# A change to a kernel

A Trainium2 kernel in raw Bass. Each change is traced through the code before it is run; then its result is given, and at the end why.

## The inputs

From the reference program:

~~~python
D_MODEL = 1024
BATCH = 1
SEQ = 256
DEPTH = 1
DEC_BATCH = 8
DEC_SEQ = 4
PAST_LEN = 256
PAGE_SIZE = 128
HEAD_DIM = 64
H_A = 8
HKV_A = 1
G_A = H_A // HKV_A
H_IDX = 8
D_IDX = 64
TOPK_A_MAX = 256
H_B = 8
HKV_B = 2
G_B = H_B // HKV_B
MOBA_BLOCK = 256
TOPK_B = 3
D_FF = 2752
ROPE_THETA = 10000.0
EPS = 1e-6
Q_BLOCK = 128
W_QA = H_A * HEAD_DIM
W_KA = HKV_A * HEAD_DIM
W_VA = HKV_A * HEAD_DIM
W_QI = H_IDX * D_IDX
W_KI = D_IDX
W_WI = H_IDX
W_QB = H_B * HEAD_DIM
W_KB = HKV_B * HEAD_DIM
W_VB = HKV_B * HEAD_DIM
N_IN = W_QA + W_KA + W_VA + W_QI + W_KI + W_WI + W_QB + W_KB + W_VB + 2 * D_MODEL
kernel_name = "hybrid_dsa_moba_macaron_step"
_drawn_inputs = setup_inputs
def setup_inputs(seed: int = 0) -> dict:
    key = jax.random.key(seed)
    ks = jax.random.split(key, 32)
    n_pages = PAST_LEN // PAGE_SIZE
    n_used = DEC_BATCH * n_pages
    n_pool = n_used + n_used // 4
    def nrm(k, shape, scale=1.0):
        return jax.random.normal(k, shape, jnp.float32) * scale
    def gain(k, shape):
        return 1.0 + 0.01 * jax.random.normal(k, shape, jnp.float32)
    page_table = jax.random.permutation(ks[7], n_pool)[:n_used].reshape(DEC_BATCH, n_pages).astype(jnp.int32)
    return {
        "x_prompt": nrm(ks[0], (BATCH, SEQ, D_MODEL)),
        "x_sample": nrm(ks[1], (DEC_BATCH, DEC_SEQ, D_MODEL)),
        "cache_k_a": nrm(ks[2], (DEPTH, n_pool, PAGE_SIZE, HKV_A, HEAD_DIM)),
        "cache_v_a": nrm(ks[3], (DEPTH, n_pool, PAGE_SIZE, HKV_A, HEAD_DIM)),
        "cache_kidx_a": nrm(ks[4], (DEPTH, n_pool, PAGE_SIZE, D_IDX)),
        "cache_k_b": nrm(ks[5], (DEPTH, n_pool, PAGE_SIZE, HKV_B, HEAD_DIM)),
        "cache_v_b": nrm(ks[6], (DEPTH, n_pool, PAGE_SIZE, HKV_B, HEAD_DIM)),
        "page_table": page_table,
        "ffn1_norm": gain(ks[8], (DEPTH, D_MODEL)),
        "ffn1_w_in": nrm(ks[9], (DEPTH, D_MODEL, 2 * D_FF), D_MODEL ** -0.5),
        "ffn1_w_out": nrm(ks[10], (DEPTH, D_FF, D_MODEL), D_FF ** -0.5),
        "mix_norm": gain(ks[11], (DEPTH, D_MODEL)),
        "w_in": nrm(ks[12], (DEPTH, D_MODEL, N_IN), D_MODEL ** -0.5),
        "q_norm_a": gain(ks[13], (DEPTH, HEAD_DIM)),
        "k_norm_a": gain(ks[14], (DEPTH, HEAD_DIM)),
        "q_norm_b": gain(ks[15], (DEPTH, HEAD_DIM)),
        "k_norm_b": gain(ks[16], (DEPTH, HEAD_DIM)),
        "gate_bias": nrm(ks[17], (DEPTH, 2 * D_MODEL), 0.01),
        "w_up_a": nrm(ks[18], (DEPTH, H_A * HEAD_DIM, D_MODEL), (H_A * HEAD_DIM) ** -0.5),
        "w_up_b": nrm(ks[19], (DEPTH, H_B * HEAD_DIM, D_MODEL), (H_B * HEAD_DIM) ** -0.5),
        "w_out": nrm(ks[20], (DEPTH, D_MODEL, D_MODEL), D_MODEL ** -0.5),
        "ffn2_norm": gain(ks[21], (DEPTH, D_MODEL)),
        "ffn2_w_in": nrm(ks[22], (DEPTH, D_MODEL, 2 * D_FF), D_MODEL ** -0.5),
        "ffn2_w_out": nrm(ks[23], (DEPTH, D_FF, D_MODEL), D_FF ** -0.5),
    }
def setup_inputs(seed=0):
    import zlib
    import numpy as np
    out = dict(_drawn_inputs(seed))
    spreads = {}
    factors = {'ffn1_norm': 7.722,
     'mix_norm': 4.898,
     'q_norm_a': 52.953,
     'k_norm_a': 32.371,
     'q_norm_b': 56.998,
     'k_norm_b': 22.032,
     'gate_bias': 64.0,
     'ffn2_norm': 42.088}
    for name, (base, spread) in spreads.items():
        noise = np.random.default_rng([zlib.crc32(name.encode()), seed]).standard_normal(out[name].shape)
        drawn = base * np.exp(spread * noise) if base else spread * noise
        out[name] = __import__('jax').numpy.asarray(drawn.astype(out[name].dtype))
    for name, factor in factors.items():
        out[name] = (out[name] * factor).astype(out[name].dtype)
    return out
~~~

## The kernel

This version passes the check below. Parts that the changes do not touch are left out, as marked.

~~~python
from contextlib import ExitStack
import numpy as np
import concourse.bass as bass
from concourse import mybir
F32 = mybir.dt.float32
F32R = mybir.dt.float32r
BF16 = mybir.dt.bfloat16
I32 = mybir.dt.int32
ALU = mybir.AluOpType
ACT = mybir.ActivationFunctionType
AX = mybir.AxisListType.X
P = 128
EPS = 1e-6
# ... lines 14 to 17 left out
NP_TOK, N_SEQ, N_NEW = 256, 8, 4
NS_TOK = N_SEQ * N_NEW
N = NP_TOK + NS_TOK
PAST = 256
PAGE = 128
NPG = PAST // PAGE
HD = 64
HEADS = 8
TOPK_PROMPT = NP_TOK // 4
TOPK_SAMPLE = (PAST + N_NEW) // 4
NK_S = PAST + NS_TOK
D = 1024
KB = D // P
DFF = 2752
FB = -(-DFF // P)
FTAIL = DFF - (FB - 1) * P
NR, NU = 6, 4
AHEAD = NU
C_ID, C_BLK, C_ONE = 0, P, 2 * P
# ... lines 37 to 39 left out
C_EXP = C_MASKS + NK_S
# ... lines 41 to 44 left out
IDX, MOBA, DSA = 0, 1, 2
def head_of(kind, block, half):
    return block + 4 * half if kind == MOBA else 2 * block + half
def shape_constants():
    c = np.zeros((P, C_ALL), np.float32)
    half = HD // 2
# ... lines 51 to 70 left out
    for kind in (MOBA, DSA):
# ... lines 72 to 75 left out
def weight_plan():
    units, first = [], {}
    def ffn(f):
        first[f"G{f}"] = len(units)
        w = f"ffn{f}_w_in"
        gate = lambda p: (KB, P, [(0, P, 0, KB, 0, P, w, 0, P * p)])
# ... lines 82 to 109 left out
        units.append((KB, sum(w for w, _ in cols), [(0, P, 0, KB, sum(w for w, _ in cols[:i]), w, "w_in", 0, at)
                                                    for i, (w, at) in enumerate(cols)]))
# ... lines 112 to 132 left out
def packed_weights(weights):
    units, _ = weight_plan()
    out = np.zeros((len(units), P, KB, P), np.float32)
    for v, (_, _, pieces) in enumerate(units):
# ... lines 137 to 147 left out
T_VB, T_VA, T_WI, T_ALL = 0, 2 * HD, 3 * HD, 3 * HD + HEADS
# ... lines 149 to 154 left out
N_STEPS = 24
STEPS_OF_SLOT = {11 + i: [2 * i, 2 * i + 1] for i in range(4)} | {16 + 2 * i: [8 + 2 * i, 9 + 2 * i] for i in range(8)}
TOK_SLOT, SCORE_SLOT = 10, 15
ROT_DELAY = 2
N_ROOTS = 2
POWER_SLOT, EXPAND_SLOT = {13: MOBA, 17: DSA}, {17: MOBA, 21: DSA}
HALF_HD = HD // 2
SEARCH_SLOT, SEARCH_STEPS = 15, 2
def step_kind(m):
    kind, a = divmod(m, 8)
# ... lines 165 to 170 stand in the diff
    return g, i == {1: 3, 0: 1, 2: 1}[form]
def build(nc, a, o):
    units, first = weight_plan()
    ctx = ExitStack()
    with ctx:
        sems = {}
        def sem(name):
            sems[name] = ctx.enter_context(nc.semaphore(name))
            return sems[name]
# ... lines 180 to 187 left out
        def new(name, shape, dt=F32):
            return sb(name, shape, dt)[0]
        raw = new("raw", [P, NR, KB, P])
        whi = new("whi", [P, NU, KB, P], F32R)
        wlo = new("wlo", [P, NU, KB, P], F32R)
        xg = new("xg", [P, GAIN_PAD + KB * N])
        gains = xg[:, 0:GAIN_PAD]
        x = xg[:, GAIN_PAD:GAIN_PAD + KB * N].rearrange("p (k n) -> p k n", k=KB)
        nhi = new("nhi", [P, KB, N], F32R)
        nlo = new("nlo", [P, KB, N], F32R)
# ... lines 198 to 212 left out
        masksb, _ = sb("masksb", [NS_TOK, NK_S], BF16, at=blk(43))
        expb, _ = sb("expb", [NS_TOK, 2 * P], BF16, at=blk(43) + 2 * NK_S)
# ... lines 215 to 218 left out
        va_pg = new("va_pg", [P, N_SEQ * NPG, HD])
        vb_pg = new("vb_pg", [P, N_SEQ * NPG, P])
        cst = new("cst", [P, C_ALL])
        ptab = new("ptab", [1, N_SEQ * NPG], I32)
        tmp = new("tmp", [P, 2, 1, N])
        act_tmp = new("act_tmp", [P, 2, 1, N])
        rms, ssq = act_tmp[:, 0, 0, :], act_tmp[:, 1, 0, :]
        rstd = new("rstd", [P, N])
# ... lines 227 to 233 stand in the diff
        qz = new("qz", [P, 3, 2 * P])
        acc1 = new("acc1", [P, 2 * P])
        acc0 = new("acc0", [P, P])
        acc_s = new("acc_s", [NS_TOK, NK_S])
        best = new("best", [P, 8])
        sel_s = new("sel_s", [NS_TOK, NK_S], BF16)
        nmax = new("nmax", [P, 4 * N_STEPS])
        rsum = new("rsum", [P, 4 * N_STEPS])
        rinv = new("rinv", [P, 4 * N_STEPS])
        qms = new("qms", [P, 2, 3 * HEADS])
        rq = new("rq", [P, 2, 3 * HEADS])
        rq_neg = new("rq_neg", [P, 2, 2 * HEADS])
        rsel = new("rsel", [P, 2, HEADS])
        rcol = new("rcol", [P, 2, 2])
        wi_p = new("wi_p", [P, 2, HEADS])
        wsel = new("wsel", [P, 2, HEADS])
        wcol = new("wcol", [P, 2])
        wexp = new("wexp", [P, 2, NS_TOK])
        assert here[0] <= nc.sbuf_usable_end, (here, nc.sbuf_usable_end)
        ps = [ctx.enter_context(nc.psum_tensor(f"ps{i}", [P, 512], F32)) for i in range(8)]
        zloc = ([qi[:, i, :] for i in range(4)] + [kv[:, i, :] for i in (0, 2, 3, 4)]
                + [qb[:, i, :] for i in range(4)] + [qa[:, i, :] for i in range(4)])
        KT_OF = {IDX: 0, MOBA: 1, DSA: 2}
        Q_OF = {IDX: qi, MOBA: qb, DSA: qa}
        K_OF = {IDX: kv[:, 1, :], MOBA: kv[:, 2, :], DSA: kv[:, 0, :]}
        c_ = lambda at, n, rows_=P: cst[0:rows_, at:at + n]
        raw_in = [sem(f"raw_in{i}") for i in range(NR)]
        (first_in, second_in, consts_in, ptab_in, pages_in, out_done) = [sem(s) for s in
            "first_in second_in consts_in ptab_in pages_in out_done".split()]
        x_in = [sem(f"x_in{i}") for i in range(len(X_PARTS))]
        scaled_gains, masks_ready, warm_ready = [sem(s) for s in "scaled_gains masks_ready warm_ready".split()]
        (squares_ready, ms_done, root_ready, n_hi, n_lo) = [sem(s) for s in
            "squares_ready ms_done root_ready n_hi n_lo".split()]
        w_hi, w_lo, unit_done = [sem(s) for s in "w_hi w_lo unit_done".split()]
        first_hi, first_lo, x_squared, sq_sum, sq_left = [sem(s) for s in
            "first_hi first_lo x_squared sq_sum sq_left".split()]
        (gate_scaled, silu_done, pair_free, prod_ready, h_hi, h_lo, down_evac) = [sem(s) for s in
            "gate_scaled silu_done pair_free prod_ready h_hi h_lo down_evac".split()]
        (z_ready, zsq_ready, zg_ready, zms_done, zroot_ready, zrstd_ready) = [sem(s) for s in
# ... lines 273 to 287 stand in the diff
        dve_chain, pool_chain = [sem(s) for s in "dve_chain pool_chain".split()]
        LOOP_UNITS, LOOP_PAIRS = 12, 6
        KEYS_AFTER = 17
        SWAP_AFTER = 10
# ... lines 292 to 296 left out
        FIRST_HALF = KB // 2
        PAGE_DMAS = 16 * 7 * N_SEQ * NPG
# ... lines 299 to 310 left out
        def x_part(k):
            return next(i for i, (a_, b_) in enumerate(X_PARTS) if a_ <= k < b_)
        def index_among(u, those):
            return those.index(u)
        def sample_columns(ap, kind, s):
            order = "p (b s m t) -> p s m b t" if kind == MOBA else "p (b m s t) -> p s m b t"
            return ap.rearrange(order, b=N_SEQ, m=4, s=2, t=N_NEW)[:, s]
# ... lines 318 to 321 left out
        Q_BANK = {MOBA: 5, DSA: 4}
        index_probs = lambda m: (probs, probsT)[m // 2 % 2][:, m % 2, :]
        def q_scales(m):
            kind, form, i = step_kind(m)
            if form == 2:
                return rcol[:, kind - 1, i:i + 1]
            half, blocks, _ = step_heads(form, i)
            c0 = form * HEADS + head_of(kind, blocks[0], half)
            step = head_of(kind, 1, 0) - head_of(kind, 0, 0)
            return rq_neg[:, kind - 1, c0:c0 + step * (len(blocks) - 1) + 1:step]
        def prompt_mask(kind, form):
            return ((c_(C_CAUSAL, 2 * P) if kind == MOBA else acc1[:]) if form == 1
                    else (c_(C_CAUSAL + P, P) if kind == MOBA else acc0[:]))
        def out_views(t, bank, kind, form):
            if form < 2:
# ... lines 337 to 343 stand in the diff
            def load_x(i):
                k0, k1 = token_columns(i)
                sp.dma_start(xg[:, k0:k1], a["gains_x"][:, k0:k1]).then_inc(x_in[i], 16)
            def load(v, it=None):
# ... lines 348 to 352 left out
                src = a["weights"][v] if it is None else a["weights"][bass.ds(v + at, 1)].rearrange("u p k c -> (u p) k c")
                if v == 0:
                    half = slice(0, FIRST_HALF)
                    sp.dma_start(raw[:, 0, half, :], src[:, half, :]).then_inc(first_in, 16)
                    sp.dma_start(raw[:, 1, half, :], a["weights"][1][:, half, :]).then_inc(second_in, 16)
                    half = slice(FIRST_HALF, KB)
                    sp.dma_start(raw[:, 0, half, :], src[:, half, :]).then_inc(raw_in[0], 16)
                    load_x(2)
                elif v == 1:
                    half = slice(FIRST_HALF, KB)
                    sp.dma_start(raw[:, 1, half, :], src[:, half, :]).then_inc(raw_in[1], 16)
                    load_x(3)
                else:
                    sp.dma_start(raw[:, v % NR, 0:nk, :], src[:, 0:nk, :]).then_inc(raw_in[v % NR], 16)
# ... lines 367 to 378 left out
            for f in (1, 2):
# ... lines 380 to 392 left out
                if f == 1:
                    for v in range(first["P"], first["G2"]):
# ... lines 395 to 397 left out
                        if v - first["P"] == KEYS_AFTER:
                            sp.wait_ge(z_final, index_among(U_KAI, ROTATED) + 1)
                            for half in range(2):
                                sp.dma_start(kv[half * HD:(half + 1) * HD, 1, :], kv[HD:P, 0, :]).then_inc(keys_apart, 16)
# ... lines 402 to 414 left out
        def _(pool):
            pool_ops = [0]
            def squares(r, ready, base):
                n = pool_ops[0]
                for k in range(KB + 1):
                    if k < KB:
# ... lines 421 to 423 left out
                        dst = sq_block[k % 2] if k else ssq
                        nc.gpsimd.tensor_tensor(dst, x[:, k, :], x[:, k, :], ALU.mult).then_inc(pool_chain, 1)
                    if k >= 2:
                        pool.wait_ge(pool_chain, n + 2 * k - 2)
                        ins = nc.gpsimd.tensor_tensor(ssq, ssq, sq_block[(k - 1) % 2], ALU.add)
                        ins.then_inc(*((pool_chain, 1) if k < KB else (squares_ready, 1)))
# ... lines 430 to 438 left out
            with pool.Fori(0, N_SEQ * NPG) as i:
                page = pool.value_load(ptab[0:1, bass.ds(i, 1)], min_val=0, max_val=n_pool - 1)
                at = bass.ds(i, 1)
                for name, dst in (("cache_kidx_a", kt_pages[0:HD, 0, at, :]), ("cache_kidx_a", kt_pages[HD:P, 0, at, :]),
# ... lines 443 to 445 left out
                    nc.gpsimd.dma_start(dst, a[name][bass.ds(page, 1), :, :].rearrange("o p d -> p o d"))\
                        .then_inc(pages_in, 16)
            squares(1, down_evac, DOWN_FREE)
            def sample_queries(kind):
# ... lines 450 to 452 left out
                for s in range(2):
                    half = slice(s * HD, (s + 1) * HD)
                    dst = sample_columns(qz[half, kind, :], kind, s)
                    src = Q_OF[kind][half, :, NP_TOK:N].rearrange("p m (b t) -> p m b t", t=N_NEW)
                    nc.gpsimd.tensor_copy(dst, src).then_inc(qz_ready, 1)
                    pool.wait_ge(qz_ready, 2 * kind + s + 1)
            for u in range(U_END):
                if u - ROT_DELAY in ROTATED:
# ... lines 461 to 464 left out
                    nc.gpsimd.tensor_tensor(z, z, c_(C_COS, N), ALU.mult).then_inc(rot_cos, 1)
# ... lines 466 to 468 left out
                    if normed_u:
# ... lines 470 to 473 left out
                        nc.gpsimd.tensor_tensor(z[0:r], z[0:r], roots[0:r, n % N_ROOTS, :], ALU.mult).then_inc(z_final, 1)
# ... lines 475 to 477 left out
                if u in POWER_SLOT:
                    k = POWER_SLOT[u] - 1
                    pool.wait_ge(qms_ready, k + 1)
                    if k == 0:
                        pool.wait_ge(minus_half, 1)
# ... lines 483 to 493 stand in the diff
            for i in range(2):
                k0, k1 = token_columns(i)
                act.dma_start(xg[:, k0:k1], a["gains_x"][:, k0:k1]).then_inc(x_in[i], 16)
            def split_hi(v, it=0):
# ... lines 498 to 501 left out
                nc.scalar.activation(whi[:, v % NU, 0:nk, 0:w], raw[:, v % NR, 0:nk, 0:w], ACT.Copy)\
                    .then_inc(w_hi, 1)
            def first_split_hi(v, half):
                act.wait_ge(raw_in[v] if half else (first_in, second_in)[v], 16)
                ks = slice(half * FIRST_HALF, (half + 1) * FIRST_HALF)
                nc.scalar.activation(whi[:, v, ks, :], raw[:, v, ks, :], ACT.Copy).then_inc(w_hi if half else first_hi, 1)
# ... lines 508 to 518 left out
            def norm_hi(r, k, it=0):
                if r == 0:
                    act.wait_ge(x_in[x_part(k)], 16)
                elif r == 1:
# ... lines 523 to 525 left out
                at = slice(k, k + 1) if isinstance(it, int) else bass.ds(4 * it + k, 1)
                g = slice(KB * r + k, KB * r + k + 1) if isinstance(it, int) else bass.ds(4 * it + KB * r + k, 1)
                nc.scalar.activation(nhi[:, at, :], x[:, at, :], ACT.Copy, scale=gains[:, g]).then_inc(n_hi, 1)
            preload(ACT.Copy)
# ... lines 530 to 542 left out
            def pair(f, p, it=0):
# ... lines 544 to 568 left out
                nc.scalar.activation(hhi[0:w, at, :], tmp[0:w, p % 2, :, :], ACT.Copy).then_inc(h_hi, 1)
# ... lines 570 to 587 left out
            def evict(m):
                n = m - 8
                act.wait_ge(probsT_done, n + 1)
                if n >= 2:
                    act.wait_ge(pv_done, n - 1)
                else:
                    act.wait_ge(score_ps, 2)
                if step_kind(m)[1] == 2:
                    nc.scalar.activation(probsT[:, n % 2, 0:256], ps[2 + n % 2][:, 0:256], ACT.Copy)
                    nc.scalar.activation(probsT[0:NS_TOK, n % 2, 256:384], ps[2 + n % 2][0:NS_TOK, 256:384],
                                         ACT.Copy).then_inc(probsT_ready, 1)
                else:
                    nc.scalar.activation(probsT[:, n % 2, :], ps[2 + n % 2][:, :], ACT.Copy).then_inc(probsT_ready, 1)
            def attend(m):
                kind, form, i = step_kind(m)
                nh, w = {1: (2, 2 * P), 0: (4, P), 2: (1, NK_S)}[form]
                if m >= 10:
                    act.wait_ge(probsT_done, m - 9)
                elif m >= 4:
                    act.wait_ge(idx_acc, m - 3)
                act.wait_ge(logits_done, m + 1)
                if kind == IDX:
                    nc.scalar.activation(index_probs(m)[:, 0:nh * w], ps[m % 2][:, 0:nh * w], ACT.Relu).then_inc(soft_done, 1)
                else:
                    act.wait_ge(max_done, m - 7)
                    for h in range(nh):
                        ins = nc.scalar.activation(probs[:, m % 2, h * w:(h + 1) * w],
                                                       ps[m % 2][:, 0:w] if form == 2 else probs[:, m % 2, h * w:(h + 1) * w],
                                                       ACT.Exp, bias=nmax[:, 4 * m + h:4 * m + h + 1],
# ... lines 617 to 627 stand in the diff
                    ins.then_inc(out_hi, 1)
            for u in range(U_END):
                for m in STEPS_OF_SLOT.get(u, []):
                    if m >= 10:
                        evict(m - 2)
                for m in STEPS_OF_SLOT.get(u, []):
                    attend(m)
                if u == TOK_SLOT:
                    for t in range(3):
                        r = P if t < 2 else NS_TOK
                        act.wait_ge(tok_T, t + 1)
# ... lines 639 to 645 stand in the diff
                if u - 1 in NORMED:
                    i = index_among(u - 1, NORMED)
                    act.wait_ge(zms_done, i + 1)
                    if i >= N_ROOTS:
# ... lines 650 to 653 left out
                if u in SCALED:
# ... lines 655 to 662 left out
                    nc.scalar.activation(z[0:r], z[0:r], ACT.Copy, scale=gains[0:r, GAIN_OF[u]:GAIN_OF[u] + 1]).then_inc(zg_ready, 1)
# ... lines 664 to 666 left out
            vu = first["U"]
            def gate(j):
                for b in (j, 8 + j):
                    act.wait_ge(z_ready, U_GATE + b + 1)
# ... lines 671 to 678 stand in the diff
            for j in range(8):
                split_hi(vu + j + AHEAD)
                act.wait_ge(m_scaled, j + 1)
                nc.scalar.activation(mhi[:, j, :], tmp[:, j % 2, 0, :], ACT.Copy).then_inc(m_hi, 1)
                if j < 4:
                    gate(j + 4)
# ... lines 685 to 694 left out
        def _(dve):
            chained = [0]
            def link(ins):
                chained[0] += 1
                ins.then_inc(dve_chain, 1)
# ... lines 700 to 705 left out
            def first_split_lo(v, half):
                if half:
# ... lines 708 to 710 left out
                ks = slice(half * FIRST_HALF, (half + 1) * FIRST_HALF)
                nc.vector.tensor_tensor(wlo[:, v, ks, :], raw[:, v, ks, :], whi[:, v, ks, :].bitcast(F32),
                                        ALU.subtract).then_inc(w_lo if half else first_lo, 1)
# ... lines 714 to 718 left out
            def norm_lo(r, k, it=0):
# ... lines 720 to 722 left out
                nc.vector.scalar_tensor_tensor(nlo[:, at, :], x[:, at, :], gains[:, g], nhi[:, at, :].bitcast(F32),
                                               ALU.mult, ALU.subtract).then_inc(n_lo, 1)
# ... lines 725 to 736 left out
            for c in (40, 42):
                nc.vector.tensor_scalar(gains[:, c:c + 1], gains[:, c:c + 1], HD ** -0.5, None, ALU.mult).then_inc(scaled_gains, 1)
# ... lines 739 to 747 left out
            def pair(f, p, it=0):
                v = first[f"G{f}"] + 2 * p + 1
                gp = (f - 1) * FB + p
                bank, up_bank, w, up = ps[2 * (p % 3)], ps[2 * (p % 3) + 1], P, slice(0, P)
# ... lines 752 to 765 left out
                nc.vector.tensor_tensor(act_tmp[0:w, p % 2, 0, :], bank[0:w, 0:N], rstd[0:w, :],
                                        ALU.mult).then_inc(gate_scaled, 1)
                if gp >= 2:
                    dve.wait_ge(h_lo, gp - 1 + LOOP_PAIRS * it)
                nc.vector.tensor_tensor(tmp[0:w, p % 2, 0, :], up_bank[up, 0:N], rstd[up, :],
                                        ALU.mult).then_inc(pair_free, 1)
# ... lines 772 to 775 left out
                nc.vector.tensor_tensor(tmp[0:w, p % 2, 0, :], act_tmp[0:w, p % 2, 0, :], tmp[0:w, p % 2, 0, :],
                                        ALU.mult).then_inc(prod_ready, 1)
# ... lines 778 to 781 left out
                dst = hlo[:, at, :] if p < FB - 1 else hhi[FTAIL:2 * FTAIL, at, :]
# ... lines 783 to 792 left out
            def down_turn(f, it, q0=0):
                v0 = first[f"D{f}"] + 6 * q0
                for j in range(LOOP_UNITS):
                    q, i = divmod(j, 6)
                    if i >= 4:
# ... lines 798 to 801 left out
                        bank = ps[(6, 4)[q % 2] + m]
# ... lines 803 to 812 left out
            nc.vector.tensor_copy(masksb[:], c_(C_MASKS, NK_S, NS_TOK)).then_inc(masks_ready, 1)
            nc.vector.tensor_copy(expb[:], c_(C_EXP, 2 * P, NS_TOK)).then_inc(masks_ready, 1)
# ... lines 815 to 830 left out
            def attend(m):
                if 8 <= m < N_STEPS:
                    kind, form, i = step_kind(m)
                    nh, w = {1: (2, 2 * P), 0: (4, P), 2: (1, NK_S)}[form]
# ... lines 835 to 838 left out
                    if form == 2:
                        link(nc.vector.tensor_reduce(nmax[:, 4 * m:4 * m + 1], ps[m % 2][:, 0:w], AX, ALU.max, negate=True))
                        nc.vector.tensor_tensor(nmax[:, 4 * m:4 * m + 1], nmax[:, 4 * m:4 * m + 1], q_scales(m), ALU.mult)\
                            .then_inc(max_done, 1)
                    else:
                        if kind == DSA and i == 0:
# ... lines 845 to 847 left out
                        for h in range(nh):
                            ins = nc.vector.tensor_tensor_reduce(
                                probs[:, m % 2, h * w:(h + 1) * w], ps[m % 2][:, h * w:(h + 1) * w], prompt_mask(kind, form),
                                q_scales(m)[:, h:h + 1], 3.0e38, ALU.add, ALU.min, nmax[:, 4 * m + h:4 * m + h + 1])
                        ins.then_inc(max_done, 1)
                if m == 8:
                    dve.wait_ge(score_ps, 2)
                    nc.vector.tensor_tensor(acc_s[:], ps[3][0:NS_TOK, 0:NK_S], c_(C_MASKS, NK_S, NS_TOK), ALU.add)\
                        .then_inc(score_ready, 1)
                    dve.wait_ge(score_ready, 1)
            def attend_late(m):
                if m < 6:
                    kind, form, i = step_kind(m)
                    half, blocks, w = step_heads(form, i)
                    acc = acc1 if form == 1 else acc0
                    mask = c_(C_CAUSAL, 2 * P) if form == 1 else c_(C_CAUSAL + P, P)
                    dve.wait_ge(soft_done, m + 1)
                    for j, b in enumerate(blocks):
                        h = 2 * b + half
                        ins = nc.vector.scalar_tensor_tensor(
                            acc[:], index_probs(m)[:, j * w:(j + 1) * w], wi_p[:, form, h:h + 1],
                            mask if i == 0 and j == 0 else acc[:], ALU.mult, ALU.add)
                        if j == len(blocks) - 1:
                            ins.then_inc(idx_acc, 1)
                            dve.wait_ge(idx_acc, m + 1)
                        else:
                            link(ins)
                if 8 <= m < N_STEPS:
# ... lines 876 to 886 stand in the diff
                    kind, form, _ = step_kind(m)
                    dve.wait_ge(out_hi, g + 1)
                    if g == 3:
                        dve.wait_ge(z_final, len(ROTATED))
                    lo_t, hi_t = (blo, bhi) if kind == MOBA else (alo, ahi)
                    for (dst, src), (hi, _) in zip(out_views(lo_t, ps[5 - g % 2], kind, form),
                                                   out_views(hi_t, ps[5 - g % 2], kind, form)):
                        ins = nc.vector.tensor_tensor(dst, src, hi.bitcast(F32), ALU.subtract)
                    ins.then_inc(out_lo, 1)
# ... lines 896 to 899 left out
            for u in range(U_END):
                if u - 1 in EXPAND_SLOT:
                    kind = EXPAND_SLOT[u - 1]
                    dve.wait_ge(rq_ps, kind)
                    hs = c_(C_HSEL, HEADS).unsqueeze(1).to_broadcast([P, 2, HEADS])
                    expanded = ps[Q_BANK[kind]][:, 4 * HEADS:6 * HEADS].rearrange("p (g h) -> p g h", g=2)
                    link(nc.vector.tensor_tensor(rsel[:], expanded, hs, ALU.mult))
                    nc.vector.tensor_reduce(rcol[:, kind - 1, :], rsel[:], AX, ALU.add).then_inc(rcol_ready, 1)
                for m in STEPS_OF_SLOT.get(u, []):
# ... lines 909 to 912 left out
                late = [m for m in STEPS_OF_SLOT.get(u, []) if m < 8]
                for m in STEPS_OF_SLOT.get(u, []):
# ... lines 915 to 919 left out
                if u in POWER_SLOT:
                    kind = POWER_SLOT[u]
                    dve.wait_ge(zms_done, len(NORMED) + 4 * kind)
                    for r, c0, c1 in ((P, 0, 2 * HEADS), (NS_TOK, 2 * HEADS, 3 * HEADS)):
                        ins = nc.vector.tensor_scalar(qms[0:r, kind - 1, c0:c1], ps[Q_BANK[kind]][0:r, c0:c1], EPS, None, ALU.add)
                    ins.then_inc(qms_ready, 1)
                dve.wait_ge(unit_done, vp + u + 1)
                bank = ps[z_bank(u)]
                if u < U_GATE:
                    w = units[vp + u][1]
                    nc.vector.tensor_tensor(zloc[u][0:w], bank[0:w, 0:N], rstd[0:w, :], ALU.mult).then_inc(z_ready, 1)
                else:
                    nc.vector.tensor_tensor(gates[:, u - U_GATE, :], bank[:, 0:N], rstd[:], ALU.mult).then_inc(z_ready, 1)
                if u:
                    split_lo(vp + u + AHEAD)
# ... lines 935 to 941 stand in the diff
                    nc.vector.tensor_tensor(rot_tmp[:, i % 2, :], rot_tmp[:, i % 2, :], c_(C_SIN, N), ALU.mult).then_inc(rot_ready, 1)
                for m in late:
                    attend_late(m)
                if u - 1 == U_KAI:
                    key_inverse_rms(U_KAI)
                if u == TOK_SLOT:
                    dve.wait_ge(tok_ready, 3)
                    nc.vector.tensor_scalar(wi_p[:], tok[:, 0:2, T_WI:T_ALL], HEADS ** -0.5, HD ** -0.5,
                                            ALU.mult, ALU.mult).then_inc(wi_ready, 1)
                    dve.wait_ge(wi_ready, 1)
                    dve.wait_ge(wexp_ps, 1)
                    hs = c_(C_HSEL, HEADS).unsqueeze(1).to_broadcast([P, 2, HEADS])
                    link(nc.vector.tensor_tensor(wsel[:], ps[3][:, 0:2 * HEADS].rearrange("p (g h) -> p g h", g=2), hs, ALU.mult))
                    link(nc.vector.tensor_reduce(wcol[:], wsel[:], AX, ALU.add))
                    link(nc.vector.tensor_scalar(wcol[:], wcol[:], HEADS ** -0.5, HD ** -0.5, ALU.mult, ALU.mult))
                    for g in range(2):
                        nc.vector.tensor_scalar(wexp[:, g, :], c_(C_EXPT + g * NS_TOK, NS_TOK), wcol[:, g:g + 1], None,
                                                ALU.mult).then_inc(wexp_ready, 1)
# ... lines 960 to 962 left out
                nc.vector.tensor_tensor(mlo[:, j, :], tmp[:, j % 2, 0, :], mhi[:, j, :].bitcast(F32), ALU.subtract).then_inc(m_lo, 1)
            def gate_b(j):
                dve.wait_ge(sig_ready, 2 * j + 2)
                dve.wait_ge(up_b_done, j + 1)
# ... lines 967 to 974 stand in the diff
                dve.wait_ge(unit_done, vu + j + 1)
                nc.vector.tensor_tensor(gates[:, j, :], gates[:, j, :], ps[UP_A_BANK[j % 4]][:, 0:N],
                                        ALU.mult).then_inc(a_gated, 1)
                dve.wait_ge(a_gated, j + 1)
# ... lines 979 to 983 left out
                if 4 <= j + 1 < 8:
                    gate_b(j + 1)
# ... lines 986 to 1000 left out
        def _(pe):
            def unit(v, out, xs, it=0, kl=None, start=True, stop=True, x_sem=None, x_base=0, done=None):
# ... lines 1003 to 1008 left out
                for i, k in enumerate(ks):
# ... lines 1010 to 1017 left out
                    ins = nc.tensor.matmul(out[0:w, 0:N], l, hi, start=False, stop=stop and done is not False and i == len(ks) - 1)
                if done is not False:
                    ins.then_inc(unit_done if done is None else done, 1)
            def tail_block(v, out):
                last = units[v][0] - 1
# ... lines 1023 to 1025 left out
            ident = c_(C_ID, P)
# ... lines 1027 to 1084 left out
            def logits(m):
                kind, form, i = step_kind(m)
                banks = (ps[0], ps[1])
                if 0 < m <= 8 or m in (16, 24):
                    pe.wait_ge(soft_done, m)
                elif m:
                    pe.wait_ge(max_done, m - 8)
                if m == 0:
                    pe.wait_ge(tok_ready, 3)
                if i == 0 and form == 1:
                    pe.wait_ge(z_final, index_among({IDX: U_KAI, MOBA: U_QB + 3, DSA: U_QA + 3}[kind], ROTATED) + 1)
# ... lines 1096 to 1107 left out
                if form == 2:
                    for g in range(2):
                        bank = banks[g]
                        if kind != IDX:
                            nc.tensor.matmul(bank[:, 0:NK_S], expb[:, g * P:(g + 1) * P],
                                             masksb[:] if kind == MOBA else sel_s[:], start=True, stop=False)
                        for b in range(4):
                            s = 4 * g + b
                            nc.tensor.matmul(bank[32 * b:32 * b + 32, 0:PAST], qz[:, kind, 32 * s:32 * s + 32],
                                             kt[:, KT_OF[kind], s, :], start=kind == IDX, stop=kind == IDX)
                        nc.tensor.matmul(bank[:, PAST:NK_S], qz[:, kind, g * P:(g + 1) * P], k_new[:, NP_TOK:N],
                                         start=kind == IDX, stop=True).then_inc(logits_done, 1)
                else:
                    _, blocks, w = step_heads(form, i)
                    nh = len(blocks)
                    for j, b in enumerate(blocks):
                        for half in range(2):
                            rows_ = slice(half * HD, (half + 1) * HD)
                            ins = nc.tensor.matmul(banks[half][:, j * w:(j + 1) * w],
                                                   Q_OF[kind][rows_, b, form * P:(form + 1) * P],
                                                   k_new[rows_, 0:w], start=True, stop=True)
                            if j == nh - 1:
                                ins.then_inc(logits_done, 1)
            def sample_scores():
                pe.wait_ge(wexp_ready, 2)
                for g in range(2):
                    pe.wait_ge(soft_done, 6 + g + 1)
                    nc.tensor.matmul(ps[3][0:NS_TOK, 0:NK_S], wexp[:, g, :], index_probs(6 + g)[:, 0:NK_S],
                                     start=g == 0, stop=g == 1).then_inc(score_ps, 1)
            def probs_T(m):
# ... lines 1138 to 1144 stand in the diff
                    pe.wait_ge(score_ready, 1)
                bank = ps[2 + n % 2]
                if form == 2:
                    for j in range(2):
                        nc.tensor.transpose(bank[:, j * P:(j + 1) * P], pr[:, j * P:(j + 1) * P], ident)
                    ins = nc.tensor.transpose(bank[0:NS_TOK, 2 * P:3 * P], pr[:, PAST:NK_S], ident)
                else:
                    for j in range(4):
                        ins = nc.tensor.transpose(bank[:, j * P:(j + 1) * P], pr[:, j * P:(j + 1) * P], ident)
                ins.then_inc(probsT_done, 1)
            def outputs(m):
                n = m - 8
                kind, form, i = step_kind(m)
                g, _ = out_group(m)
                bank = ps[5 - g % 2]
                pe.wait_ge(probsT_ready, n + 2)
                if i == 0 and g >= 2:
                    pe.wait_ge(out_lo, g - 1)
# ... lines 1163 to 1185 stand in the diff
                    tiles = w // P
                    for j, b in enumerate(blocks):
                        for t in range(tiles):
                            for half in range(2):
                                vc = T_VA if kind == DSA else T_VB + half * HD
                                c0 = (j * tiles + t) * P
                                ins = nc.tensor.matmul(bank[half * HD:(half + 1) * HD, b * P:(b + 1) * P],
                                                       tok[:, t, vc:vc + HD], probsT[:, half, c0:c0 + P],
# ... lines 1194 to 1199 stand in the diff
                if steps:
                    logits(steps[0])
                if u == TOK_SLOT:
                    pe.wait_ge(z_ready, U_VW + 1)
                    for t in range(3):
                        r = P if t < 2 else NS_TOK
                        tc_ = slice(t * P, t * P + r)
                        for b, w, c0 in ((3, P, T_VB), (4, HD + HEADS, T_VA)):
                            ins = nc.tensor.transpose(ps[(2, 3, 0)[t]][0:r, c0:c0 + w], kv[0:w, b, tc_], cst[0:w, C_ID:C_ID + w])
                        ins.then_inc(tok_T, 1)
# ... lines 1210 to 1213 left out
                elif u > 1:
                    unit(vp + u, ps[z_bank(u)], normed)
                if u - 1 in SCALED[len(NORMED):]:
                    i = index_among(u - 1, SCALED)
                    k, j = divmod(i - len(NORMED), 4)
                    bank = ps[Q_BANK[k + 1]]
# ... lines 1220 to 1222 left out
                    for t in (0, 2, 1):
                        r = P if t < 2 else NS_TOK
                        ins = nc.tensor.matmul(bank[0:r, t * HEADS:(t + 1) * HEADS], act_tmp[:, i % 2, 0, t * P:t * P + r],
                                               c_(C_QSEL + (4 * k + j) * HEADS, HEADS), start=j == 0 and t == 0, stop=j == 3 and t == 1)
                    ins.then_inc(zms_done, 1)
                if u in EXPAND_SLOT:
                    k = EXPAND_SLOT[u] - 1
                    pe.wait_ge(rq_ready, 2 * k + 2)
                    for g in range(2):
                        ins = nc.tensor.matmul(ps[Q_BANK[k + 1]][:, (4 + g) * HEADS:(5 + g) * HEADS],
                                               c_(C_EXP + g * P, P, NS_TOK), rq[0:NS_TOK, k, 2 * HEADS:3 * HEADS],
                                               start=True, stop=True)
                    ins.then_inc(rq_ps, 1)
# ... lines 1236 to 1241 left out
                if u == TOK_SLOT:
                    pe.wait_ge(tok_ready, 3)
                    for g in range(2):
                        ins = nc.tensor.matmul(ps[3][:, g * HEADS:(g + 1) * HEADS], c_(C_EXP + g * P, P, NS_TOK),
                                               tok[0:NS_TOK, 2, T_WI:T_ALL], start=True, stop=True)
                    ins.then_inc(wexp_ps, 1)
                if u == SCORE_SLOT:
# ... lines 1249 to 1254 stand in the diff
            vu = first["U"]
            up_a = lambda j: unit(vu + j, ps[UP_A_BANK[j % 4]], lambda k: (ahi[:, k, :], alo[:, k, :], P), kl=range(4))
            up_b = lambda j: unit(vu + j, ps[UP_B_BANK[j % 4]], lambda k: (bhi[:, k - 4, :], blo[:, k - 4, :], P),
                                  kl=range(4, 8), done=up_b_done)
            pe.wait_ge(out_lo, 3)
            pe.wait_ge(z_ready, U_END - 1)
            up_b(0)
# ... lines 1262 to 1267 stand in the diff
            for j in range(8):
                if j >= 4:
                    pe.wait_ge(b_gated, j - 3)
                    up_b(j)
# ... lines 1272 to 1283 left out
WIDE_GAINS = "ffn1_norm mix_norm ffn2_norm gate_bias".split()
HEAD_GAINS = "q_norm_a k_norm_a q_norm_b k_norm_b".split()
LAYER_WEIGHTS = "ffn1_w_in ffn1_w_out w_in w_up_a w_up_b w_out ffn2_w_in ffn2_w_out".split()
def kernel(**inputs):
# ... lines 1288 to 1290 left out
    get = lambda name: np.asarray(inputs[name])
    laid = {"weights": packed_weights({n: get(n)[0] for n in LAYER_WEIGHTS})}
    tokens = np.concatenate([get("x_prompt").reshape(NP_TOK, D), get("x_sample").reshape(NS_TOK, D)])
    rows = [get(n).reshape(-1, P) for n in WIDE_GAINS] + [np.tile(get(n).reshape(1, HD), (1, 2)) for n in HEAD_GAINS]
# ... lines 1295 to 1298 left out
    laid["page_table"] = get("page_table")
    pool = get("cache_k_a").shape[1]
    laid["cache_k_a"] = get("cache_k_a").reshape(pool, PAGE, HD).transpose(0, 2, 1)
    laid["cache_kidx_a"] = get("cache_kidx_a").reshape(pool, PAGE, HD).transpose(0, 2, 1)
    laid["cache_k_b"] = get("cache_k_b").reshape(pool, PAGE, 2 * HD).transpose(0, 2, 1)
# ... lines 1304 to 1314 left out
    new = {n: r[f"out_{n}"].T for n in ("k_a", "v_a", "kidx", "k_b", "v_b")}
# ... lines 1316 to 1319 left out
~~~

## The check

Each version is built for the chip and then run in the instruction-level simulator with its race detector on. The run must end, and the outputs must be finite and agree with the reference within bounds. A version can fail by a data race, a semaphore race, a deadlock, NaN or inf, wrong values, a read of memory that it has not written, or a refusal by the build. The simulator fills memory that was never written with NaN and refuses most reads of bytes that still belong to an earlier tile.

## Change 1, to the kernel above

~~~diff
--- before.py
+++ after.py
@@ -165,6 +165,8 @@
     return (kind, 1, a) if a < 4 else (kind, 0, a - 4) if a < 6 else (kind, 2, a - 6)
 def step_heads(form, i):
     return (i % 2, [i - i % 2, i - i % 2 + 1], 2 * P) if form == 1 else (i, [0, 1, 2, 3], P)
+def weighed(m):
+    return sum(step_kind(n)[1] < 2 for n in range(8, m + 1))
 def out_group(m):
     kind, form, i = step_kind(m)
     g = (kind - 1) * 3 + {1: 0, 0: 1, 2: 2}[form]
@@ -227,7 +229,7 @@
         sq_block = (act_tmp[:, 0, 0, :], rstd[:, :])
         eps_col = new("eps_col", [P, 16])
         rot_tmp = tmp[:, :, 0, :]
-        va2 = new("va2", [NS_TOK, P])
+        pvs = new("pvs", [P, 2, P])
         tok = new("tok", [P, 3, T_ALL])
         probs = new("probs", [P, 2, 512])
         probsT = new("probsT", [P, 2, 512])
@@ -273,15 +275,15 @@
             "z_ready zsq_ready zg_ready zms_done zroot_ready zrstd_ready".split()]
         swapped = [sem(f"swapped{i}") for i in range(2)]
         rot_ready, rot_cos, rot_sum, z_final = [sem(s) for s in "rot_ready rot_cos rot_sum z_final".split()]
-        (tok_T, tok_ready, va2_ready, wi_ready, wexp_ps, wexp_ready) = [sem(s) for s in
-            "tok_T tok_ready va2_ready wi_ready wexp_ps wexp_ready".split()]
+        (tok_T, tok_ready, wi_ready, wexp_ps, wexp_ready) = [sem(s) for s in
+            "tok_T tok_ready wi_ready wexp_ps wexp_ready".split()]
         (qms_ready, rq_ready, rq_ps, rcol_ready, minus_half) = [sem(s) for s in
             "qms_ready rq_ready rq_ps rcol_ready minus_half".split()]
         keys_apart, keys_twice = sem("keys_apart"), sem("keys_twice")
         qz_zero, qz_ready = [sem(s) for s in "qz_zero qz_ready".split()]
         (logits_done, max_done, soft_done, rinv_ready, probs_ready, probsT_done, probsT_ready) = [sem(s) for s in
             "logits_done max_done soft_done rinv_ready probs_ready probsT_done probsT_ready".split()]
-        pv_done, out_hi, out_lo = [sem(s) for s in "pv_done out_hi out_lo".split()]
+        pv_done, pv_weighed, out_T, out_hi, out_lo = [sem(s) for s in "pv_done pv_weighed out_T out_hi out_lo".split()]
         idx_acc, score_ps, score_ready, sel_ready = [sem(s) for s in "idx_acc score_ps score_ready sel_ready".split()]
         (up_b_done, sig_ready, a_gated, b_gated, m_scaled, m_hi, m_lo, o_evac) = [sem(s) for s in
             "up_b_done sig_ready a_gated b_gated m_scaled m_hi m_lo o_evac".split()]
@@ -337,7 +339,7 @@
                 return [(t[:, :, form * P:(form + 1) * P], bank[:, :].rearrange("p (m q) -> p m q", m=4))]
             halves = [slice(s * HD, (s + 1) * HD) for s in range(2)]
             return [(t[h, :, NP_TOK:N].rearrange("p m (b t) -> p m b t", t=N_NEW),
-                     sample_columns(bank[h, 0:2 * P], kind, s)) for s, h in enumerate(halves)]
+                     sample_columns(bank[h, 2 * P:4 * P], kind, s)) for s, h in enumerate(halves)]
         block = ctx.enter_context(nc.Block())
         @block.sync
         def _(sp):
@@ -483,11 +485,6 @@
                     for r, c0, c1 in ((P, 0, 2 * HEADS), (NS_TOK, 2 * HEADS, 3 * HEADS)):
                         nc.gpsimd.tensor_tensor(rq[0:r, k, c0:c1], qms[0:r, k, c0:c1],
                                                 eps_col[0:r, 3:4].to_broadcast([r, c1 - c0]), ALU.pow).then_inc(rq_ready, 1)
-                if u == TOK_SLOT:
-                    pool.wait_ge(tok_ready, 3)
-                    for s in range(2):
-                        nc.gpsimd.tensor_copy(va2[:, s * HD:(s + 1) * HD], tok[0:NS_TOK, 2, T_VA:T_WI]).then_inc(va2_ready, 1)
-                        pool.wait_ge(va2_ready, s + 1)
             squares(2, o_evac, 0)
         @block.scalar
         def _(act):
@@ -617,11 +614,28 @@
                                                        scale=q_scales(m) if form == 2 else -1.0,
                                                        accum_out=rsum[:, 4 * m + h:4 * m + h + 1])
                     ins.then_inc(soft_done, 1)
+            def weigh_samples(kind):
+                w = P if kind == MOBA else HD
+                if kind == DSA:
+                    act.wait_ge(out_T, 1)
+                for i in range(2):
+                    m = 8 * kind + 6 + i
+                    act.wait_ge(rinv_ready, m - 7)
+                    act.wait_ge(pv_done, m - 7)
+                    src = ps[5 - out_group(m)[0] % 2][:, i * P:i * P + w]
+                    dst = pvs[:, i, :]
+                    if kind == DSA:
+                        src = src.unsqueeze(1).to_broadcast([P, 2, HD])
+                        dst = dst.rearrange("p (s d) -> p s d", s=2)
+                    nc.scalar.activation(dst, src, ACT.Copy, scale=rinv[:, 4 * m:4 * m + 1]).then_inc(pv_weighed, 1)
             def outputs_hi(m):
                 if m >= 8 and out_group(m)[1]:
                     g = out_group(m)[0]
                     kind, form, _ = step_kind(m)
-                    act.wait_ge(pv_done, m - 8 + 1)
+                    if form == 2:
+                        act.wait_ge(out_T, kind)
+                    else:
+                        act.wait_ge(pv_done, m - 8 + 1)
                     dst_t = bhi if kind == MOBA else ahi
                     for dst, src in out_views(dst_t, ps[5 - g % 2], kind, form):
                         ins = nc.scalar.activation(dst, src, ACT.Copy)
@@ -639,7 +653,12 @@
                         nc.scalar.activation(tok[0:r, t, :], ps[(2, 3, 0)[t]][0:r, 0:T_ALL], ACT.Copy).then_inc(tok_ready, 1)
                 split_hi(vp + u + AHEAD)
                 for m in STEPS_OF_SLOT.get(u, []):
-                    outputs_hi(m - 2)
+                    if step_kind(m - 2)[1] < 2:
+                        outputs_hi(m - 2)
+                    elif m - 2 == 8 * MOBA + 6:
+                        weigh_samples(MOBA)
+                if 8 * MOBA + 8 in STEPS_OF_SLOT.get(u - 1, []):
+                    outputs_hi(8 * MOBA + 7)
                 if u == 0:
                     preload(ACT.Sqrt)
                     root(1)
@@ -671,8 +690,9 @@
                     nc.scalar.activation(gates[:, b, :], gates[:, b, :], ACT.Sigmoid,
                                          bias=gains[:, 24 + b:25 + b]).then_inc(sig_ready, 1)
             gate(0)
+            weigh_samples(DSA)
+            gate(1)
             outputs_hi(N_STEPS - 1)
-            gate(1)
             gate(2)
             gate(3)
             act.wait_ge(out_done, 16 * 5)
@@ -876,11 +896,12 @@
                     nh, w = {1: (2, 2 * P), 0: (4, P), 2: (1, NK_S)}[step_kind(m)[1]]
                     dve.wait_ge(soft_done, m + 1)
                     nc.vector.reciprocal(rinv[:, 4 * m:4 * m + nh], rsum[:, 4 * m:4 * m + nh]).then_inc(rinv_ready, 1)
-                    dve.wait_ge(rinv_ready, m - 7)
-                    for h in range(nh):
-                        pv = probs[:, m % 2, h * w:(h + 1) * w]
-                        ins = nc.vector.tensor_scalar(pv, pv, rinv[:, 4 * m + h:4 * m + h + 1], None, ALU.mult)
-                    ins.then_inc(probs_ready, 1)
+                    if step_kind(m)[1] < 2:
+                        dve.wait_ge(rinv_ready, m - 7)
+                        for h in range(nh):
+                            pv = probs[:, m % 2, h * w:(h + 1) * w]
+                            ins = nc.vector.tensor_scalar(pv, pv, rinv[:, 4 * m + h:4 * m + h + 1], None, ALU.mult)
+                        ins.then_inc(probs_ready, 1)
             def outputs_lo(m):
                 if m >= 8 and out_group(m)[1]:
                     g = out_group(m)[0]
@@ -935,7 +956,10 @@
                 if u - 2 == U_KB:
                     key_inverse_rms(U_KB)
                 for m in STEPS_OF_SLOT.get(u, []):
-                    outputs_lo(m - 2)
+                    if step_kind(m - 2)[1] < 2:
+                        outputs_lo(m - 2)
+                if 8 * MOBA + 8 in STEPS_OF_SLOT.get(u - 1, []):
+                    outputs_lo(8 * MOBA + 7)
                 if u - ROT_DELAY in ROTATED:
                     i = index_among(u - ROT_DELAY, ROTATED)
                     dve.wait_ge(swapped[i % 2], SWAP_INC * (i // 2 + 1))
@@ -967,8 +991,8 @@
                 nc.vector.tensor_tensor(gates[:, 8 + j, :], gates[:, 8 + j, :], ps[UP_B_BANK[j % 4]][:, 0:N],
                                         ALU.mult).then_inc(b_gated, 1)
             gate_b(0)
+            gate_b(1)
             outputs_lo(N_STEPS - 1)
-            gate_b(1)
             gate_b(2)
             gate_b(3)
             for j in range(8):
@@ -1138,7 +1162,10 @@
                 n = m - 8
                 form = step_kind(m)[1]
                 pr = probs[:, m % 2, :]
-                pe.wait_ge(probs_ready, n + 1)
+                if form == 2:
+                    pe.wait_ge(soft_done, m + 1)
+                else:
+                    pe.wait_ge(probs_ready, weighed(m))
                 if n >= 2:
                     pe.wait_ge(probsT_ready, n - 1)
                 if n == 1:
@@ -1163,23 +1190,19 @@
                 if i == 0 and g < 2:
                     pe.wait_ge(rcol_ready, g + 1)
                 if form == 2:
-                    if kind == DSA:
-                        pe.wait_ge(va2_ready, 2)
-                    v_new = va2[:, :] if kind == DSA else tok[0:NS_TOK, 2, T_VB:T_VA]
+                    w = P if kind == MOBA else HD
+                    v_new = tok[0:NS_TOK, 2, T_VB:T_VA] if kind == MOBA else tok[0:NS_TOK, 2, T_VA:T_WI]
                     for i in range(2):
                         pT = probsT[:, i, :]
-                        cols = slice(i * P, (i + 1) * P)
-                        nc.tensor.matmul(bank[:, cols], v_new, pT[0:NS_TOK, 2 * P:3 * P], start=True, stop=False)
-                        for b in range(4):
-                            for j in range(NPG):
+                        cols = slice(i * P, i * P + w)
+                        nc.tensor.matmul(bank[:, cols], pT[0:NS_TOK, 2 * P:3 * P], v_new, start=True, stop=False)
+                        for j in range(NPG):
+                            for b in range(4):
                                 pg = (4 * i + b) * NPG + j
-                                last = b == 3 and j == NPG - 1
-                                rhs = pT[:, j * P + 32 * b:j * P + 32 * b + 32]
-                                dst = slice(i * P + 32 * b, i * P + 32 * b + 32)
-                                for s in range(2):
-                                    half = slice(s * HD, (s + 1) * HD)
-                                    values = vb_pg[:, pg, half] if kind == MOBA else va_pg[:, pg, :]
-                                    ins = nc.tensor.matmul(bank[half, dst], values, rhs, start=False, stop=last)
+                                rows_ = slice(32 * b, 32 * b + 32)
+                                ins = nc.tensor.matmul(bank[rows_, cols], pT[:, j * P + 32 * b:j * P + 32 * b + 32],
+                                                       (vb_pg if kind == MOBA else va_pg)[:, pg, :],
+                                                       start=False, stop=j == NPG - 1)
                         ins.then_inc(pv_done, 1)
                 else:
                     _, blocks, w = step_heads(form, i)
@@ -1194,6 +1217,12 @@
                                                        start=t == 0, stop=t == tiles - 1)
                                 if j == len(blocks) - 1 and t == tiles - 1:
                                     ins.then_inc(pv_done, 1)
+            def outputs_T(kind):
+                bank = ps[5 - out_group(8 * kind + 6)[0] % 2]
+                pe.wait_ge(pv_weighed, 2 * kind)
+                for i in range(2):
+                    ins = nc.tensor.transpose(bank[:, (2 + i) * P:(3 + i) * P], pvs[:, i, :], ident)
+                ins.then_inc(out_T, 1)
             vp = first["P"]
             for u in range(U_END):
                 steps = STEPS_OF_SLOT.get(u, [])
@@ -1249,6 +1278,8 @@
                     sample_scores()
                 if steps and steps[0] >= 10:
                     outputs(steps[0] - 2)
+                if 8 * MOBA + 8 in STEPS_OF_SLOT.get(u - 1, []):
+                    outputs_T(MOBA)
                 for m in STEPS_OF_SLOT.get(u - 1, []):
                     if m >= 8:
                         probs_T(m)
@@ -1262,6 +1293,7 @@
             outputs(N_STEPS - 2)
             pe.wait_ge(z_ready, U_END)
             up_b(1)
+            outputs_T(DSA)
             up_b(2)
             up_b(3)
             pe.wait_ge(out_lo, 6)
~~~

### Trace

1. Hunks in order.
 - New `weighed(m)` counts steps from 8 to m with form below 2.
 - `va2` [32,128] becomes `pvs` [128,2,128], 512 B more per partition.
 - `va2_ready` goes; `pv_weighed` and `out_T` are new.
 - `out_views` form 2 reads columns 256:512 of the bank instead of 0:256.
 - The Pool copies into `va2` go.
 - ACT gains `weigh_samples`; `outputs_hi` of form 2 waits `out_T`; it moves to slot 25 and to after `gate(1)`.
 - DVE no longer scales form 2 `probs`; `outputs_lo` moves likewise.
 - PE `probs_T` changes its wait, `outputs` form 2 swaps operands, and `outputs_T` is new, in slot 25 and after `up_b(1)`.

2. `weighed` counts. Forms 1 and 0 are m = 8..13 and 16..21. `weighed(8)`=1, `weighed(13)`=6, `weighed(16)`=7, `weighed(21)`=12. The DVE increments `probs_ready` only inside the new `if step_kind(m)[1] < 2`, giving 6 after step 13 and 7 after step 16. The counts agree. For form 2 the PE waits `soft_done, m + 1`; that semaphore rises once per step from m=0, so 15 is step 14. The transposes read what ACT's Exp wrote.

3. Shapes of the new product, MOBA, i=0. Stationary `pT[0:NS_TOK, 2 * P:3 * P]` is [32,128] and moving `v_new` is [32,128], giving [128 queries,128 dims] at columns 0:128. Then for j=0,1 and b=0..3, the stationary is [128 keys,32 queries], the moving is `vb_pg[:, pg, :]` [128,128], and the output is rows 32b..32b+31. Page (4i+b)*2+j runs 0..7 for i=0 and 8..15 for i=1. Output starts 0/32/64/96 are legal column tiles. For DSA, w=64 and `tok[..., T_VA:T_WI]` is columns 128:192, which is 64 wide. All operands are on-chip F32.

4. Do the accumulate bits survive? The start=True matmul covers all four quadrants and sets the bits of its columns; the later ones add. At i=1, start=True clears the bank's bits, including those for i=0, but i=0 gets no further matmul. Data stay, as the Trainium skill's PSUM page says. Values hold.

5. Layout after the transpose. `pvs[:, i, :]` is queries by dims; the transpose puts dims on partitions and queries of group i at columns (2+i)*128. MOBA: dims 0:64 are value head 0, and `sample_columns(bank[h, 2 * P:4 * P], kind, s)` takes half s from partition half s. This is the same pairing as `values = vb_pg[:, pg, half]` had. DSA: the source is broadcast to both halves, matching the old doubled `va2`. Row scaling by `rinv[:, 4 * m]` equals scaling the probabilities first, since query rows are the same partitions as in `ps[m % 2]`. Every byte of columns 256:512 is written by two [128,128] transposes.

6. Counts for MOBA. ACT slot 24 has steps 16,17; m-2=14 calls `weigh_samples(MOBA)`, and m-2=15 calls nothing. It waits `rinv_ready` 7 then 8, and `pv_done` 7 then 8. PE `outputs(14)` in slot 24 raises `pv_done` to 7 after i=0 and 8 after i=1. `pv_weighed` reaches 2, `outputs_T(MOBA)` in slot 25 passes and `out_T` becomes 1; ACT in slot 25 then raises `out_hi` to 3, DVE `out_lo` to 3. PE needs `out_lo` 3 only at `outputs(20)`, slot 30. For negative m-2 (m=0), `step_kind` gives form 2 and neither branch acts.

7. Deadlock at the tail? PE: up_b(0), outputs(22), up_b(1), outputs_T(DSA). ACT: gate(0), weigh (needs `pv_done` 16), gate(1), outputs_hi(23) (needs `out_T` 2). DVE: gate_b(0), gate_b(1) (needs `sig_ready` 4 and `up_b_done` 2), outputs_lo(23). ACT's gate(1) comes after the weigh, which needs only outputs(22); up_b(1) precedes outputs_T. No cycle. The evictions of steps 22 and 23 are in lines left out; the old `outputs_hi(23)` needed them before its `pv_done` 16 too. The up_b banks are left out, but the DSA result sat in bank 4 across up_b(1..3) before as well.

8. Reuse of `pvs`: the DSA weigh waits `out_T, 1`, so the MOBA transposes have read it. `probs` reuse at m=16: ACT waits `probsT_done` 7, step 14's transposes; DVE's wait in its `attend` is left out, and that overwrite and its reader are unaltered. `probsT` reuse waits `pv_done`, whose counts are unaltered.

9. Who touches bank 5 while ACT weighs? Group 2 gives `ps[5]`. PE's i=0 products write columns 0:128 and end with `ins.then_inc(pv_done, 1)`, bringing 7. With no wait between, PE goes on to i=1: one [128,128] start matmul over all partitions, then eight 32-row matmuls, all into columns 128:256 of the same `ps[5]`. ACT's i=0 wait is `act.wait_ge(pv_done, m - 7)` with m=14, which is 7, and then it reads `src = ps[5][:, 0:128]`. Does anything else hold ACT until 8? `rinv_ready` 7 comes from DVE. Before the weigh, ACT did evict(14), evict(15), attend(16), attend(17) and split_hi. The evictions feed `outputs(14)`, and logits(16) is issued earlier in PE's slot 24. None of the printed waits needs i=1's products.

10. Is that a clash although the columns differ? The addresses are disjoint: 0:128 against 128:256. One PSUM bank is 512 fp32 columns, so both are one bank, and the read covers all four quadrants. The Trainium skill's PSUM page says a TensorE write and a ScalarE read of one bank and quadrant together raise PSUM_COLLISION, even on disjoint columns, and that guarding must be per bank, not per address. The removed form had no such overlap: `outputs_hi` waited `pv_done` m-8+1 = 8 for m=15, after both halves.

11. DSA repeats it in bank 4: i=0 waits `pv_done` 15 while PE's i=1 writes columns 128:256 until 16. There ACT's gate(0) lies between, which may hide the overlap in time but orders nothing. The second read of each kind, after 8 or 16, is clear of PE writes: the next PE write to the bank is `outputs_T`, held by `pv_weighed` 2*kind. DVE's `outputs_lo` follows `out_hi`.

12. Weighing. Values, shapes, counts and progress close. The open fault is ACT's first weighing read, released by `pv_done` 7, against PE's i=1 matmuls into the same bank and quadrants, first met at slot 24 and again at the tail. Whether it is caught depends on bank-level detection or on actual overlap in time, so a pass remains possible. The forecast is a bank conflict on PSUM between PE and ACT.

Verdict before the run: it fails with a data race (chance of passing: 36 in 100).

### Result

The version failed with a data race.

~~~text
PsumBankConflict: PSUM bank conflict (core 0): Activation READ(ps5) and the earlier PE WRITE(ps5) both use PSUM bank 5, partitions 0-31, and nothing orders them: the earlier instruction is PE instruction #2331 and engine Activation is only synchronized with PE instructions through #2325.
Prior Instruction I-5550 :  PE Matmult out=[dt.float32@ps5_set+128:[[512, 32], [1, 128]]] in=[dt.float32@vb_pg_75_set+1152:[[2048, 128], [1, 128]], dt.float32@probsT_85_set+640:[[1024, 128], [1, 32]]] start_tensor_calc=False stop_tensor_calc=True tile_size=(128, 32) tile_position=(0, 0) 
Current Instruction I-1872 : ACT Activation wait:S[pv_done]>=7 out=[dt.float32@pvs_82_set:[[256, 128], [1, 128]]] in=[dt.float32@ps5_set:[[512, 128], [1, 128]], 0, dt.float32@rinv_94_set+56:[[96, 128], [1, 1]], 0] func=ActivationFunctionType.Copy  update:S[pv_weighed]++1
~~~

## Trying a fix

Steps 9 and 10 found this fault, and step 11 its DSA twin. I-1872, waiting on `pv_done` 7, reads `ps5` columns 0:128; I-5550 writes from column 128. ACT knows PE through #2325, not #2331. Both reads must wait for both products, `8 * kind`.

~~~diff
--- before.py
+++ after.py
@@ -622,5 +622,5 @@
                     m = 8 * kind + 6 + i
                     act.wait_ge(rinv_ready, m - 7)
-                    act.wait_ge(pv_done, m - 7)
+                    act.wait_ge(pv_done, 8 * kind)
                     src = ps[5 - out_group(m)[0] % 2][:, i * P:i * P + w]
                     dst = pvs[:, i, :]
~~~

The counts 8 and 16 are raised by the last i=1 products, so no PE write of `outputs` overlaps a weighing read; `outputs_T` is held by `pv_weighed`. PE reaches both counts without any weighing, so no new cycle arises, and no space is added. What remains is a second fault that the first one hid: a left-out wait or bank at slot 25 or the tail. That risk is moderate. Chance of passing: 80 in 100.

The patched version passed the check.

The pass confirms the cause and raises no second fault; the patched version was not run on a chip. The sentence "PE reaches both counts without any weighing" is false for 16: before `outputs(22)` PE waits for `out_lo` 3, which needs `out_T` 1 and so the MOBA weighing. That weighing waits only for 8, which PE reaches without it, so there is still no cycle. The patch cures the fault at both places: the one line gives 8 for MOBA and 16 for DSA. It gives up the overlap of the i=0 weighing with PE's i=1 products; the i=1 weighing waited for those counts already. The rest of the change stays. The left-out waits and banks named as a risk drew no objection.

## Why change 1 failed

The deciding rule is that two engines may not use one PSUM bank and quadrant unordered, even at disjoint columns; the Trainium skill's PSUM page states it. Before the change, `outputs_hi` was ACT's read of this result, and its wait for 8 covered both passes; DVE's `outputs_lo` came after it through `out_hi`.

On a chip (not run) an actual overlap raises PSUM_COLLISION and mostly corrupts the read, by that page, so this is harm and not only an objection of the checker.

The trace in hindsight. The forecast was right. Steps 9 and 10 decided it.

Step 6 is false in "PE needs `out_lo` 3 only at `outputs(20)`": the tail also has `pe.wait_ge(out_lo, 3)`, which is harmless. Step 11 is false in saying that PE's i=1 writes columns 128:256 for DSA: there `w` is `HD`, so `cols` is 128:192. The bank and the quadrants are the same, so its conclusion stands. Step 12's doubt, that catching it "depends on bank-level detection or on actual overlap in time", is settled: the message names the bank and says "nothing orders them".

The evictions and the `up_b` banks in step 7, the DVE wait in step 8, and step 11's claim that the next PE write to each bank is `outputs_T`, rested on left-out lines (`z_bank` and `UP_B_BANK` are not printed); the check of the patched version raised no objection to them.

To carry over. When a change makes another engine read part of a PSUM bank after an intermediate semaphore count, check that each of the producer's matmuls in that bank and quadrant, not only those in the columns read, is ordered either before the read or after it.
